# A change to a kernel

A Trainium2 kernel in raw Bass. Each change is traced through the code before it is run; then its result is given, and at the end why.

## The inputs

From the reference program:

~~~python
D_MODEL = 2048
BATCH = 1
SEQ = 256
DEPTH = 1
ATTN_HEAD_DIM = 64
D_ATTN = D_MODEL // 2
N_ATTN_HEADS = D_ATTN // ATTN_HEAD_DIM
ROT_DIM = ATTN_HEAD_DIM // 4
ROPE_THETA = 500000.0
DILATED_PATTERNS = ((128, 1), (512, 4), (2048, 16))
ATTN_BLOCK = 128
SSM_HEAD_DIM = 64
D_SSM = D_MODEL // 2
N_SSM_HEADS = D_SSM // SSM_HEAD_DIM
SSM_GROUPS = 4
SSM_STATE = 128
CONV_WIDTH = 4
SSD_CHUNK = 128
D_CONV = D_SSM + 2 * SSM_GROUPS * SSM_STATE
DT_MIN = 1e-3
DT_MAX = 1e-1
D_MIX = D_ATTN + D_SSM
D_IN = 3 * D_ATTN + D_SSM + D_CONV + N_SSM_HEADS
N_MEM = 256
N_CROSS_HEADS = 4
CROSS_HEAD_DIM = 128
D_CROSS = N_CROSS_HEADS * CROSS_HEAD_DIM
D_FF = 4 * D_MODEL
EPS = 1e-6
PLE_DIM = 256
RMS_EPS = 1e-6
N_HEADS = 16
QK_NOPE_DIM = 128
QK_ROPE_DIM = 64
V_HEAD_DIM = 128
QK_HEAD_DIM = QK_NOPE_DIM + QK_ROPE_DIM
Q_LORA_RANK = 768
KV_LORA_RANK = 512
ROPE_THETA_2 = 10000.0
Q_BLOCK = 128
D_RNN = D_MODEL
RNN_BLOCKS = 16
RNN_BLOCK_DIM = D_RNN // RNN_BLOCKS
LRU_C = 8.0
def setup_inputs(seed=0):
    out = dict(first_inputs(seed))
    for name, value in second_inputs(seed + 1).items():
        if name != "x":
            out[name + "_2"] = value
    return out
def setup_inputs(seed=0):
    import zlib
    import numpy as np
    out = dict(_drawn_inputs(seed))
    spreads = {}
    factors = {'g_q': 4.307,
     'g_k': 3.848,
     'g_attn_out': 3.756,
     'conv_b': 3.072,
     'g_ssm_out': 4.007,
     'g_cross': 8.0,
     'g_mem': 8.0,
     'g_cq': 8.0,
     'g_ck': 8.0,
     'g_mlp': 2.855,
     'b_gate_2': 62.296,
     'q_norm_2': 8.0,
     'kv_norm_2': 5.996,
     'conv_b_2': 41.584,
     'b_rg_a_2': 200.0,
     'b_rg_x_2': 64.0,
     'ple_norm_2': 200.0,
     'w_rg_a_2': 64.0,
     'w_rg_x_2': 7.306,
     'lru_lambda_2': 60.336,
     'ffn_norm_2': 8.0,
     'w_peer_q_2': 4.476,
     'peer_subkeys_2': 4.473,
     'peer_u_2': 4.93,
     'peer_v_2': 4.438,
     'p_2': 6.385,
     'w_ple_gate_2': 8.0,
     'w_ple_proj_2': 6.396}
    for name, (base, spread) in spreads.items():
        noise = np.random.default_rng([zlib.crc32(name.encode()), seed]).standard_normal(out[name].shape)
        drawn = base * np.exp(spread * noise) if base else spread * noise
        out[name] = jnp.asarray(drawn.astype(out[name].dtype))
    for name, factor in factors.items():
        out[name] = (out[name] * factor).astype(out[name].dtype)
    return out
~~~

## The kernel

This version passes the check below. Parts that the changes do not touch are left out, as marked.

~~~python
from contextlib import ExitStack
import numpy as np
import concourse.bass as bass
from concourse import mybir
F32 = mybir.dt.float32
U32 = mybir.dt.uint32
I32 = mybir.dt.int32
R32 = mybir.dt.float32r
ALU = mybir.AluOpType
ACT = mybir.ActivationFunctionType
AXX = mybir.AxisListType.X
NEG = -1e30
EPS = 1e-6
T = 256
# ... lines 15 to 41 left out
class Layer:
# ... lines 43 to 50 left out
    def done(self, c):
        b, j = divmod(c, self.per)
        return self.after(self.unit0 + (b + 1) * self.parts - 1, j)
    def end(self):
        return self.done0 + self.units * self.per
def stream():
    out, u, c, d = {}, 0, 0, 0
    for row in LAYERS:
        a = out[row[0]] = Layer(row, u, c, d)
        u, c, d = u + a.units, c + a.n, a.end()
    return out, u
def counted(items):
    at, out = 0, {}
    for name, n in items:
        out[name] = at
# ... lines 66 to 72 stand in the diff
SQ = counted([("g_mix", 4), ("mem", 4), ("attn", 2), ("ssm", 4), ("g_cross", 16),
              ("g_mlp", 16), ("attn_norm", 16), ("q_norm", 2), ("kv_norm", 1), ("ffn_norm", 16), ("ple_norm", 8),
              ("final", 16)])
HSQ = counted([("rope", 4), ("ck", 1), ("cq", 1)])
NORM = counted([("g_mix", 1), ("mem", 1), ("attn", 1), ("ssm", 4), ("g_cross", 1), ("g_mlp", 1), ("attn_norm", 1),
                ("q_norm", 1), ("kv_norm", 1), ("ffn_norm", 1), ("ple_norm", 1), ("final", 1)])
HEAD, EXP = {"attn": 0, "cross": 16, "mla": 20}, {"attn": 0, "mla": 16}
RXN = {"g_mix": 1, "g_cross": 3, "g_mlp": 4, "attn_norm": 5, "ffn_norm": 6, "ple_norm": 7}
NORMED = counted([(n, 16) for n in ("g_mix", "g_cross", "g_mlp", "attn_norm", "ffn_norm", "ple_norm")])
class Engine:
    def __init__(self, e, own=None):
        self.e, self.own, self.n, self.met, self.last = e, own, 0, {}, None
    def wait_ge(self, sem, n):
        if n > self.met.get(id(sem), 0):
            self.met[id(sem)] = n
            self.e.wait_ge(sem, n)
# ... lines 89 to 91 left out
    def done(self, ins, sig=None):
        if sig is None:
            self.n += 1
            sig = (self.own, self.n)
        ins.then_inc(sig[0], 1)
        self.last = sig
def step(g):
    if g is not None:
        next(g, None)
def drain(g):
    for _ in g:
# ... lines 103 to 113 left out
    for _ in g:
        step(g)
        yield
def build(nc, A, out):
    ctx = ExitStack()
    with ctx:
        def sb(name, shape, dt=F32):
            return ctx.enter_context(nc.sbuf_tensor(name, shape, dt))
        def sem(name):
            return ctx.enter_context(nc.semaphore(name))
        co, ncon = offsets(CONSTS)
        vo, nvec = offsets(VECS)
        L, NUNITS = stream()
        STREAM = [A[n][i] for n, a in L.items() for i in range(a.units)]
        X = sb("X", [128, 16, T])
        with nc.sbuf_tensor("HF", [128, 2, 16 * T], F32) as HF:
            pass
        HS = sb("HS", [128, 2, 16 * T], R32)
        with nc.sbuf_tensor("BIG", [128, 20480], F32) as BIG:
# ... lines 133 to 139 left out
        TMP = sb("TMP", [128, 2, 1024])
        RS = sb("RS", [128, 2, T])
        SM = sb("SM", [128, 512])
        GT = sb("GT", [128, T])
        KEEP = sb("KEEP", [128, 4, T])
        GA = sb("GA", [128, 2, 128])
        RX, CX = KEEP[:, 2, :], KEEP[:, 3, :]
        PS = [ctx.enter_context(nc.psum_tensor(f"ps{i}", [128, 512], F32)) for i in range(8)]
# ... lines 148 to 150 left out
        def score_bank(k):
            return PS[4 + k % 2][:, :]
        def con(name):
            o, n = co[name]
            return CON[:, o:o + n]
        def vec(name, i=0, n=1):
            o = vo[name][0] + i
            return VEC[:, o:o + n]
# ... lines 159 to 170 left out
        mix, hg = [bigr(4096, 16), bigr(8192, 16)], [hs[0], bigr(4096, 16)]
# ... lines 172 to 202 left out
        QP = HF[:, 0, 0:2048].rearrange("p (c t) -> p c t", t=T)
        K2 = HF[:, :, :].rearrange("p a b -> p (a b)")[:, 2048:6144].rearrange("p (c t) -> p c t", t=T)
        V2 = [HF[:, 1, 2048:4096], big(4096, 2048)]
        MP, MPT = [big(6144, 512), big(6656, 512), big(7168, 512)], TMP[:, 0, 0:384]
        HN = big(0, 4096).rearrange("p (i d) -> p i d", i=2)
        SC = big(4096, 4096).rearrange("p (i c n) -> p i c n", i=2, c=16)
# ... lines 209 to 214 stand in the diff
        EX = CS1[:, 0, :].bitcast(U32).rearrange("p (i k) -> p i k", i=2)
        DOT = CS1[:, 1, :].rearrange("p (i k) -> p i k", i=2)
        OUT = chunks(0, 16)
# ... lines 218 to 235 stand in the diff
        s_rg, s_trig, s_mask = sem("w_rg_in"), sem("trig2_in"), sem("mask2_in")
        s_sk, s_p = sem("subkeys_in"), sem("p_in")
        s_row = [sem(f"rows{i}_in") for i in range(5)]
        s_store = [sem(f"out{i}_stored") for i in range(4)]
        s_hi, s_lo, s_mm = sem("unit_high"), sem("unit_low"), sem("products_done")
        s_bank = [sem(f"bank{i}_evacuated") for i in range(3)]
        s_score, s_sfree = sem("score_filled"), [sem(f"score{i}_free") for i in range(2)]
        s_turn, s_tfree = sem("turn_filled"), sem("turn_free")
        s_out, s_ofree = sem("out_filled"), sem("out_free")
        s_square, s_sq, s_nfree = sem("squares_ready"), sem("squares_summed"), sem("norm_free")
        s_nhi, s_nlo, s_rx = sem("normed_high"), sem("normed_low"), sem("rstd_ready")
# ... lines 247 to 259 left out
                                                       sem("rg_exp"), sem("rg_arg"), sem("rg_sqrt"), sem("rg_scanned"))
        s_gelu, s_ym, s_gin, s_gate = sem("y_gelu"), sem("y_gated"), sem("gate_in"), sem("gate_sigmoid")
        s_yhi, s_ys = sem("y_high"), sem("y_cut")
        s_low, s_lowhi, s_lowcut = sem("low_scaled"), sem("low_high"), sem("low_cut")
# ... lines 264 to 270 stand in the diff
        s_ang, s_lin, s_lexp, s_alog = sem("angles_ready"), sem("log1p_in"), sem("log1p_exp"), sem("a_log_exp")
        s_halfhi, s_hsquare, s_hsum = sem("rms_high"), sem("head_squares"), sem("head_squares_summed")
        def rms_groups(nch):
            at, c = [], 0
            while c < nch:
                m = min(1 if c == 0 else 3 if c == 1 else 4, nch - c)
                at.append((c, m))
# ... lines 278 to 282 left out
        def sig_score(k):
            return s_sfree[k % 2], k // 2 + 1
# ... lines 285 to 291 left out
        def sync(e):
            for u in range(NUNITS):
# ... lines 294 to 296 left out
                if u == L["w2_low"].unit0 + 6:
# ... lines 298 to 301 left out
                    e.wait_ge(s_ofree, OUTS["attn"] + 16)
                    e.dma_start(con("mask"), A["mask2"]).then_inc(s_mask, 16)
# ... lines 304 to 312 left out
            for i in range(4):
                e.wait_ge(s_store[i], 16)
        @block.gpsimd
# ... lines 316 to 327 stand in the diff
                                     in_offset=bass.IndirectOffsetOnAxis(ap=EX[:, i, 16 * h + k:16 * h + k + 1], axis=0)
                                     ).then_inc(s_row[slot], 16)
        @block.tensor
        def tensor(e):
            pe = Engine(e)
            xbc, cut, xr, scanned, pq = [0], [False], [0], [0], [0]
            def mm(o, l, r, start, stop):
                return e.matmul(o, l, r, start=start, stop=stop, skip_group_check=True)
            def tr(o, i):
                k = i.shape[0]
                return e.transpose(o, i, con("ident")[0:k, 0:k])
            def bank_done(L, c):
                pe.wait_ge(*sig_bank(L, c))
            def score_free(k):
                if k >= 2:
                    pe.wait_ge(s_sfree[k % 2], k // 2)
# ... lines 344 to 373 left out
            def normed(name):
                def src(k):
                    pe.wait_ge(s_nlo, NORMED[name] + k + 1)
# ... lines 377 to 383 left out
            def ones(n, q, sq, m, first, last):
                if first:
                    pe.wait_ge(s_nfree, n)
                pe.wait_ge(s_square, q + 1)
                for k in range(m):
                    p = mm(norm_bank[:, 0:T], con("ones"), sq[:, k, :], first and k == 0, last and k == m - 1)
                p.then_inc(s_sq, 1)
            def norm_sum(name, j, m=1):
                ones(NORM[name], SQ[name] + j, sq_slot(j * m, m), m, j == 0, (j + 1) * m == 16)
# ... lines 393 to 397 left out
            def norm_end(name):
                for c in range(13, 16):
                    norm_sum(name, c)
            def columns(row, n, t):
                pe.wait_ge(s_rx, n)
                pe.wait_ge(s_tfree, t)
# ... lines 404 to 411 left out
            def head_rstd(nch, per, k, q):
                rows = nch * per
                sel, w = (con("sel2"), 30) if per == 2 else (con("sel1"), 3)
                score_free(k)
                for c in range(nch):
# ... lines 417 to 420 left out
                    if c % 4 == 3:
                        p.then_inc(s_score if c == nch - 1 else s_hsum, 1)
            def norm_rope():
                head_rstd(16, 2, SCORE["rope_rms"], HSQ["rope"])
                yield
                for c in range(16):
# ... lines 427 to 432 left out
                    p.then_inc(s_score, 1)
# ... lines 434 to 436 left out
                    else:
                        pe.wait_ge(*sig_score(k))
                    score_free(k + 1)
                    mm(score_bank(k + 1)[:, 0:T], con("rot1"), QK[:, c, :], True, True).then_inc(s_score, 1)
# ... lines 441 to 449 left out
            def before():
                yield from norm_rope()
                yield from mem_sums()
            def softmax_head(name, h, score, P, PT, causal, vl, lo, rows, ahead=2):
                k = SCORE[name] + h
                score_free(k)
                score(score_bank(k)).then_inc(s_score, 1)
# ... lines 457 to 460 left out
                pe.wait_ge(s_tfree, t)
# ... lines 462 to 465 left out
                pe.wait_ge(s_tfree, t + 1)
                pe.wait_ge(s_ofree, OUTS[name] + h)
# ... lines 468 to 475 left out
            def attn(h):
                c, lo = h // 2, 64 * (h % 2)
                def score(b):
# ... lines 479 to 487 left out
            def ssd_pre():
                for _ in range(4):
                    yield
                for s, src in enumerate((ACS, DT)):
                    pe.wait_ge(s_acs, 1)
                    pe.wait_ge(s_tfree, TURN["acs"] + s)
# ... lines 494 to 497 left out
            def turned(src, t):
                pe.wait_ge(s_tfree, t)
# ... lines 500 to 517 left out
            def ssd_head(h):
# ... lines 519 to 521 left out
                if h % 4 == 0:
# ... lines 523 to 527 left out
                    p.then_inc(s_score, 1)
                k += 1
                score_free(k)
                mm(score_bank(k)[:, 0:T], con("ident")[0:16, h:h + 1].to_broadcast([16, 128]), ACS, True,
                   True).then_inc(s_score, 1)
# ... lines 533 to 535 left out
                pe.wait_ge(s_tfree, t)
                mm(tr_bank[:, 0:64], BT[:, g * 128:g * 128 + 128], XW, True, True).then_inc(s_turn, 1)
                yield
                ob = out_bank[lo:lo + 64, 0:T]
                pe.wait_ge(s_tfree, t + 1)
                pe.wait_ge(s_ofree, OUTS["ssd"] + h)
                mm(ob[:, 0:128], XST[:, 0, h * 64:h * 64 + 64], WW[h % 2][:, 0:128], True, True)
                mm(ob[:, 128:T], XST[:, 1, h * 64:h * 64 + 64], WW[h % 2][:, 128:T], True, False)
                mm(ob[:, 128:T], PV, ECS[h % 3], False, True).then_inc(s_out, 1)
                yield
            def head_norm(name):
# ... lines 547 to 549 left out
                for c in range(4):
                    pe.wait_ge(s_rb, n)
                    score_free(k + 1 + c)
                    mm(score_bank(k + 1 + c)[:, 0:T], con("ident")[0:4, c:c + 1].to_broadcast([4, 128]), SM[0:4, 0:T], True,
                       True).then_inc(s_score, 1)
# ... lines 555 to 611 left out
            def cross(h):
                def score(b):
                    pe.wait_ge(*sig_score(SCORE["cq"] + 4))
# ... lines 615 to 629 left out
            def rglru():
                for c0 in range(0, 16, 4):
# ... lines 632 to 634 left out
                    for c in range(c0, c0 + 4):
# ... lines 636 to 640 left out
                        mm(score_bank(k)[:, T:2 * T], WRG[:, 2048 + c * 128:2048 + c * 128 + 128], XR[:, c, :], True,
                           True).then_inc(s_score, 1)
# ... lines 643 to 658 left out
            def rope2(k, buf):
                score_free(k)
                mm(score_bank(k)[:, 0:T], con("rot2"), buf, True, True).then_inc(s_score, 1)
# ... lines 662 to 677 left out
            def mla(h):
                lo = 64 * (h % 2)
                def score(b):
# ... lines 681 to 690 left out
            drain(pipeline(mla(h) for h in range(16)))
# ... lines 692 to 694 left out
            def rows():
                for _ in range(4):
                    yield
                pe.wait_ge(s_hk, 1)
# ... lines 699 to 704 left out
            def scoring():
                for h in range(8):
# ... lines 707 to 717 left out
                    p.then_inc(s_score, 1)
                    yield
            g_row, g_sc = rows(), scoring()
            def beside():
                while True:
                    step(g_row)
                    step(g_row)
                    step(g_sc)
                    yield
            def evac_pq(c):
                pq[0] = c + 1
# ... lines 729 to 747 stand in the diff
                if c:
                    gated(c - 1)
            dense(L["w2_pg"], cut_by(hg, s_nlo, lambda k: NORMED["ple_norm"] + k + 1), evac_pg)
            gated(15)
        @block.scalar
        def scalar(e):
            s = Engine(e, s_a)
            xbc, cut, xr, scanned, pq = [0], [False], [0], [0], [0]
            def act(o, i, f, sig=None, bias=0.0, scale=1.0, acc=None):
                s.prev()
                if acc is not None:
                    s.done(e.activation(o, i, f, bias=bias, scale=scale, accum_out=acc), sig)
                else:
                    s.done(e.activation(o, i, f, bias=bias, scale=scale), sig)
# ... lines 762 to 764 left out
            def bank_done(L, c):
                s.wait_ge(*sig_bank(L, c))
# ... lines 767 to 782 left out
            def normed_high(name, gain, c, m=1, fresh=None):
                n = NORMED[name]
                for j in range(c, c + m):
                    act(hn_of(name)[0][:, j, :], X[:, j, :], ACT.Identity, (s_nhi, n + j + 1), scale=vec(gain, j))
                if c >= 8:
                    s.wait_ge(s_sq, SQ[name] + (c - 8) // m + 1)
                act(sq_slot(c, m), X[:, c:c + m, :], ACT.Square, (s_square, SQ[name] + c // m + 1))
            def rstd(name, n, groups, dst, div):
                s.wait_ge(s_sq, groups)
# ... lines 792 to 798 stand in the diff
                    normed_high(name, name, c)
                return evac
            def angles():
                e.dma_start(MEM, A["memT"]).then_inc(s_mem, 16)
                for _ in range(6):
# ... lines 804 to 808 left out
            def head_rstd(src, nch, k, q, n, dst, rows):
# ... lines 810 to 813 left out
                s.wait_ge(s_score, k + 1)
# ... lines 815 to 823 left out
            def mem_sums():
                s.wait_ge(s_mem, 16)
                s.wait_ge(s_qkr, 16)
                for j in range(4):
                    if j >= 2:
                        s.wait_ge(s_sq, SQ["mem"] + j - 1)
# ... lines 830 to 835 left out
            def before():
                yield from norm_rope()
                yield from mem_sums()
            def softmax_head(name, h, P, PT, scale, masked, causal, o, lo, rows, ahead=2):
                k, n = SCORE[name] + h, HEAD[name] + h
                s.wait_ge(s_max, n + 1)
                for i in range(2):
                    d = den(h)
                    if masked:
                        act(P[:, i * T:i * T + T], P[:, i * T:i * T + T], ACT.Exp, (s_exp, EXP[name] + h + 1) if i else None,
                            bias=d[:, i:i + 1], acc=d[:, 2 + i:3 + i])
                    else:
                        if h >= 3:
                            s.wait_ge(s_turn, TURN[name] + h - 2)
                        act(P[:, i * T:i * T + T], score_bank(k)[:, i * T:i * T + T], ACT.Exp, sig_score(k) if i else None,
                            bias=d[:, i:i + 1], scale=scale, acc=d[:, 2 + i:3 + i])
# ... lines 852 to 855 left out
                if h:
                    s.wait_ge(s_out, OUTS[name] + h)
                copy(PT[:, 0:w], tr_bank[:, 0:w], (s_tfree, t + 1))
                yield
                s.wait_ge(s_out, OUTS[name] + h + 1)
# ... lines 861 to 887 left out
            def ssd_head(h):
                k, t = SCORE["ssd"] + h + h // 4 + 1, TURN["ssd0"] + h + 2 * (h // 8)
                s.wait_ge(s_seg, h + 1)
                if h >= 3:
                    s.wait_ge(s_out, OUTS["ssd"] + h - 2)
# ... lines 893 to 897 left out
                if h:
                    s.wait_ge(s_out, OUTS["ssd"] + h)
# ... lines 900 to 940 left out
            for i in range(4):
                e.dma_start(X[:, 4 * i:4 * i + 4, :], A["xT"][:, 4 * i:4 * i + 4, :]).then_inc(s_x[i], 16)
# ... lines 943 to 957 left out
            def evac_v(c):
                block, i = divmod(c, 2)
                s.wait_ge(s_mm, L["w_v"].done(c))
                s.wait_ge(s_tfree, TURN["rx"] + 1)
                act(VT[:, i, 256 * block:256 * block + 256], bank(L["w_v"], c)[:, 0:256], ACT.Identity, sig_bank(L["w_v"], c),
                    scale=SM[:, 289 + i:290 + i])
# ... lines 964 to 985 left out
            def evac_cv(c):
                block, i = divmod(c, 2)
                s.wait_ge(s_mm, L["w_cv"].done(c))
                s.wait_ge(s_tfree, TURN["mem"] + 1)
# ... lines 990 to 1026 left out
            def rglru():
                for c0 in range(0, 16, 4):
# ... lines 1029 to 1034 left out
                    for j in range(4):
                        k = SCORE["rglru"] + c0 + j
                        s.wait_ge(s_score, k + 1)
# ... lines 1038 to 1082 left out
            def evac_uq(c):
                s.wait_ge(s_mm, L["w2_uq"].done(c))
                copy(QN[:, c, :] if c < 16 else QP[:, c - 16, :], bank(L["w2_uq"], c)[:, 0:T], sig_bank(L["w2_uq"], c))
            dense(L["w2_uq"], evac_uq)
            def evac_k2(c):
                s.wait_ge(s_mm, L["w2_uk"].done(c))
                copy(K2[:, c, :], bank(L["w2_uk"], c)[:, 0:T], sig_bank(L["w2_uk"], c))
            dense(L["w2_uk"], evac_k2)
            def evac_v2(c):
                block, i = divmod(c, 2)
                s.wait_ge(s_mm, L["w2_uv"].done(c))
# ... lines 1094 to 1096 left out
            def mla(h):
                yield from softmax_head("mla", h, MP[h % 3], MPT, 192.0 ** -0.5, True, True, QN[:, h, :], 0, 128)
            drain(pipeline(mla(h) for h in range(16)))
# ... lines 1100 to 1110 left out
            def rows():
# ... lines 1112 to 1120 left out
            def scoring():
                for h in range(8):
# ... lines 1123 to 1125 left out
                    s.wait_ge(s_score, k + 1)
# ... lines 1127 to 1136 left out
            def evac_pq(c):
                pq[0] = c + 1
            dense(L["w_pq"], evac_pq, beside())
            drain(g_sc)
            s.wait_ge(s_mm, L["w_pq"].end())
            s.wait_ge(s_p, 16)
            copy(pin[0], PTF, (s_phi, 1))
            def evac_pr(c):
# ... lines 1145 to 1160 stand in the diff
                s.wait_ge(s_res, c + 1)
                if c >= 2:
                    s.wait_ge(s_sq, SQ["final"] + c - 1)
                act(tmp(c % 2)[:, 0, :], X[:, c, :], ACT.Square, (s_square, SQ["final"] + c + 1))
            dense(L["w2_pg"], evac_pg)
            rstd("final", 0, SQ["final"] + 16, RS[:, 0, :], 2048)
        @block.vector
        def vector(e):
            v = Engine(e, s_v)
            xbc, cut, xr, scanned, pq, rowed, late = [0], [False], [0], [0], [0], [False], [False]
            found = [0]
# ... lines 1172 to 1177 left out
            def tt(o, a, b, op, sig=None):
                v.prev()
                v.done(e.tensor_tensor(o, a, b, op), sig)
            def stt(o, a, s, b, op0, op1, sig=None):
                v.prev()
                v.done(e.scalar_tensor_tensor(out=o, in0=a, scalar=s, in1=b, op0=op0, op1=op1), sig)
# ... lines 1184 to 1186 left out
            def recip(o, i, sig=None):
                v.prev()
                v.done(e.reciprocal(o, i), sig)
# ... lines 1190 to 1195 left out
            def bank_done(L, c):
                v.wait_ge(*sig_bank(L, c))
# ... lines 1198 to 1212 left out
            def scaled(o, L, c, sig=None, rows=128):
                v.wait_ge(s_mm, L.done(c))
                tt(o, bank(L, c)[0:rows, 0:T], RX[0:rows, :], ALU.mult, sig or sig_bank(L, c))
            def normed_low(name, c):
                n = NORMED[name] + c + 1
                hi, lo = hn_of(name)
                v.wait_ge(s_nhi, n)
                stt(lo[:, c, :], X[:, c, :], vec(name, c), hi[:, c, :].bitcast(F32), ALU.mult, ALU.subtract, (s_nlo, n))
            def norm_end(name):
                normed_low(name, 15)
                v.wait_ge(s_nfree, NORM[name] + 1)
                recip(RX, RX, (s_rx, RXN[name]))
            def add_x(L, c):
                v.wait_ge(s_mm, L.done(c))
# ... lines 1227 to 1256 left out
            def head_rstd(k, dst, n):
                v.wait_ge(*sig_score(k))
                recip(dst, dst, (s_rb, n))
            def norm_rope():
                head_rstd(SCORE["rope_rms"], SM[0:32, 0:T], 1)
                yield
                for c in range(16):
                    k = SCORE["rope"] + 2 * c
                    v.wait_ge(s_score, k + 1)
# ... lines 1266 to 1271 left out
                    v.wait_ge(s_score, k + 2)
# ... lines 1273 to 1277 left out
            def mem_sums():
                for _ in range(4):
                    yield
                v.wait_ge(s_nfree, NORM["mem"] + 1)
# ... lines 1282 to 1286 left out
            def before():
                yield from norm_rope()
                yield from mem_sums()
            def softmax_head(name, h, P, ring, scale, mask, causal, ahead=2):
                k, n, t, d = SCORE[name] + h, HEAD[name] + h, TURN[name] + h, den(h)
                v.wait_ge(s_score, k + 1)
# ... lines 1293 to 1303 left out
                else:
                    v.wait_ge(*sig_score(k))
# ... lines 1306 to 1344 left out
            def ssd_b():
# ... lines 1346 to 1348 left out
                v.wait_ge(s_turn, TURN["bt"] + 1)
# ... lines 1350 to 1360 left out
            def ssd_head(h):
                g, c, lo = h // 4, h // 2, 64 * (h % 2)
                k, E_, W, ecs = SCORE["ssd"] + h + g, EE[h % 2], WW[h % 2], ECS[h % 3]
                if h % 4 == 0:
                    v.wait_ge(s_score, k + 1)
# ... lines 1366 to 1368 left out
                v.wait_ge(s_score, k + 1)
# ... lines 1370 to 1374 left out
                if h:
                    v.wait_ge(s_turn, TURN["ssd0"] + h + 2 * ((h - 1) // 8))
                ts(XW, XST[:, 0, h * 64:h * 64 + 64], E_[:, 127:128], DTT[:, 0, h:h + 1], ALU.mult, ALU.mult)
                if h >= 2:
                    v.wait_ge(s_out, OUTS["ssd"] + h - 1)
# ... lines 1380 to 1386 left out
                v.wait_ge(s_out, OUTS["ssd"] + h + 1)
# ... lines 1388 to 1393 left out
            def head_norm(name, src, g, n):
# ... lines 1395 to 1397 left out
                for c in range(4):
                    v.wait_ge(s_score, k + 2 + c)
# ... lines 1400 to 1402 left out
            def rms_steps(name, n, src, sums, r, gain, half, halves, hi, lo, sem, j0):
                for _ in range(sums):
                    yield
                v.wait_ge(s_nfree, NORM[name] + n + 1)
# ... lines 1407 to 1472 left out
            def evac_ck(c):
                v.wait_ge(s_mm, L["w_ck"].done(c))
                tt(CK[:, c, :], bank(L["w_ck"], c)[:, 0:T], KEEP[:, 0, :], ALU.mult, sig_bank(L["w_ck"], c))
            v.wait_ge(s_ofree, 16)
# ... lines 1477 to 1493 left out
            for half in range(2):
                up, down = L[f"w_up{half}"], L[f"w_down{half}"]
                def evac_up(c):
                    n, buf = 32 * half + c + 1, tmp(c % 2)
                    v.wait_ge(s_mm, up.done(c))
# ... lines 1499 to 1508 left out
            def rglru():
                for c0 in range(0, 16, 4):
# ... lines 1511 to 1514 left out
                    for j in range(4):
                        yield
                        v.wait_ge(*sig_score(SCORE["rglru"] + c0 + j))
# ... lines 1518 to 1551 left out
            def rope2(k, buf, sig):
                rt = TMP[:, 1, 0:T]
                v.wait_ge(s_score, k + 1)
# ... lines 1555 to 1562 left out
            def evac_yo(c):
                v.wait_ge(s_mm, L["w2_rnn_o"].done(c))
# ... lines 1565 to 1576 left out
            def mla(h):
                yield from softmax_head("mla", h, MP[h % 3], 3, 192.0 ** -0.5, con("mask"), True)
            drain(pipeline(mla(h) for h in range(16)))
# ... lines 1580 to 1583 left out
            def evac_ao(c):
                v.wait_ge(s_mm, L["w2_ao"].done(c))
# ... lines 1586 to 1593 left out
            def rows():
# ... lines 1595 to 1602 left out
            def top16(vals, v16, i16):
# ... lines 1604 to 1606 left out
                v.done(e.max_index(i16[:, 0:8], v16[:, 0:8], vals))
                yield
                v.prev()
                v.done(e.match_replace(vals, v16[:, 0:8], vals, -3e38))
                v.prev()
                v.done(e.max(v16[:, 8:16], vals))
                v.prev()
# ... lines 1614 to 1620 stand in the diff
                BV, BI = RT[:, 96:112], RT[:, 112:128].bitcast(U32)
                PI, PF, I12 = RT[:, 128:160].bitcast(U32), RT[:, 160:192], RT[:, 192:224]
                CAND, EQ = RT[:, 256:512], RT[:, 512:1024].rearrange("p (k j) -> p k j", j=16)
                EQ4 = EQ.rearrange("p (a k) j -> p a k j", a=2)
                v.wait_ge(*sig_score(SCORE["score"] + h))
                for half in range(2):
                    yield from top16(SC[:, i, 2 * h + half, :], TOPV[:, half, :], TOPI[:, half, :])
                copy(TOPF, TOPI)
                tt(CAND.rearrange("p (a b) -> p a b", a=16), TOPV[:, 0, :].unsqueeze(2).to_broadcast([128, 16, 16]),
                   TOPV[:, 1, :].unsqueeze(1).to_broadcast([128, 16, 16]), ALU.add)
                yield
# ... lines 1632 to 1641 left out
                total(I12, EQ, ALU.add)
                yield
                stt(I12[:, 0:16], I12[:, 0:16], 128.0, I12[:, 16:32], ALU.mult, ALU.add)
                ts(GA[:, i, 16 * h:16 * h + 16], BV, BV[:, 0:1], None, ALU.subtract)
                copy(EX[:, i, 16 * h:16 * h + 16], I12[:, 0:16], (s_ext, n + 1))
                found[0] = n + 1
            def arrived(q):
# ... lines 1649 to 1702 stand in the diff
                    step(g_row)
                    step(g_row)
                    step(g_ex)
                    yield
            def evac_pq(c):
                if c >= 8:
                    v.wait_ge(s_score, SCORE["score"] + c // 2 - 3)
                scaled(PQ[:, c % 8, :], L["w_pq"], c)
                pq[0] = c + 1
            dense(L["w_pq"], evac_pq, beside())
            late[0] = True
            v.wait_ge(s_phi, 1)
# ... lines 1715 to 1728 stand in the diff
                tt(PRJ[:, c, :], PRJ[:, c, :], GT[:, :], ALU.mult)
                tt(X[:, c, :], X[:, c, :], PRJ[:, c, :], ALU.add, (s_res, c + 1))
            dense(L["w2_pg"], evac_pg)
            v.wait_ge(s_nfree, NORM["final"] + 1)
            recip(RS[:, 0, :], RS[:, 0, :])
            for c in range(16):
                stt(OUT[:, c, :], X[:, c, :], vec("final_norm", c), RS[:, 0, :], ALU.mult, ALU.mult,
# ... lines 1736 to 1774 left out
def kernel(**inp):
# ... lines 1776 to 1833 left out
    vec = {
# ... lines 1835 to 1856 left out
~~~

## The check

Each version is built for the chip and then run in the instruction-level simulator with its race detector on. The run must end, and the outputs must be finite and agree with the reference within bounds. A version can fail by a data race, a semaphore race, a deadlock, NaN or inf, wrong values, a read of memory that it has not written, or a refusal by the build. The simulator fills memory that was never written with NaN and refuses most reads of bytes that still belong to an earlier tile.

## Change 1, to the kernel above

~~~diff
--- before.py
+++ after.py
@@ -66,7 +66,7 @@
         at += n
     return out
 SCORE = counted([("rope_rms", 1), ("rope", 32), ("attn", 16), ("ssd", 20), ("ck", 5), ("cq", 5), ("cross", 4),
-                 ("rglru", 16), ("kr", 1), ("qp", 8), ("mla", 16), ("score", 8), ("acc", 8)])
+                 ("rglru", 16), ("kr", 1), ("qp", 8), ("mla", 16), ("score", 8)])
 TURN = counted([("rx", 1), ("mem", 1), ("acs", 2), ("attn", 16), ("bt", 1), ("xst0", 2), ("ssd0", 8), ("xst4", 2),
                 ("ssd8", 8), ("cross", 4), ("mla", 16), ("rows", 8)])
 OUTS = counted([("attn", 16), ("ssd", 16), ("cross", 4), ("mla", 16)])
@@ -209,6 +209,8 @@
         ACC = HF[:, 1, :].rearrange("p (i d) -> p i d", i=2)
         PQ, SK, HK = chunks(8192, 8), big(10240, 2048), chunks(14336, 16)
         ROWS = [big(12288 + 2048 * i, 2048) for i in range(4)] + [HF[:, 0, 0:2048]]
+        DIAG = [HF[:, 0, 3584 + 128 * i:3712 + 128 * i] for i in range(4)]
+        SQT = [TMP[:, 1, 512 * j:512 * j + 512].rearrange("p (c t) -> p c t", c=4) for j in range(2)]
         PTF = HF[:, 0, 3072:3584].rearrange("p (c t) -> p c t", t=T)
         PRJ = chunks(8192, 16)
         RT = TMP[:, 0, :]
@@ -218,18 +220,27 @@
         def den(h):
             return SM[:, 256 + 8 * (h % 4):264 + 8 * (h % 4)]
         def gates(n):
-            h, i = divmod(n, 2)
-            o = 384 + 2 * (8 * i + h)
+            i, h = divmod(n, 8)
+            o = 384 + 2 * n
             return GA[:, i, 16 * h:16 * h + 16], DOT[:, i, 16 * h:16 * h + 16], SM[:, o:o + 2]
-        gathers = [("u", 0, k) for k in range(16)]
-        for n in range(1, 16):
-            gathers += [("u", n, k) for k in range(16)] + [("v", n - 1, k) for k in range(16)]
-        gathers += [("v", 15, k) for k in range(16)]
-        taken, place, used = {g: q for q, g in enumerate(gathers)}, [], [[] for _ in ROWS]
-        for q in range(len(gathers)):
-            s = q % 4 if q < 32 else (q + 2) % 5
-            place.append((s, len(used[s]) + 1, used[s][-1] if used[s] else None))
-            used[s].append(q)
+        us, vs = [[(x, n, k) for n in range(16) for k in range(16)] for x in ("u", "v")]
+        gathers = []
+        for a in range(256):
+            gathers.append(us[a])
+            while vs and a >= 16 * vs[0][1] + 17 and (256 - len(vs)) * 224 < (a - 31) * 240:
+                gathers.append(vs.pop(0))
+        gathers += vs
+        taken = {g: q for q, g in enumerate(gathers)}
+        def by_vector(g):
+            return g[0] == "u" or g[2] % 4 == 3
+        place, used, turn, seen = [], [[] for _ in ROWS], [], [0, 0]
+        for q, g in enumerate(gathers):
+            b = q % 4 if q < 32 else (q + 2) % 5
+            place.append((b, len(used[b]) + 1, used[b][-1] if used[b] else None))
+            used[b].append(q)
+            seen[by_vector(g)] += 1
+            turn.append(seen[by_vector(g)])
+        HALF0 = taken["v", 7, 15]
         s_con, s_vec, s_pos, s_mem = sem("con_in"), sem("vec_in"), sem("positions_in"), sem("mem_in")
         s_x = [sem(f"x{i}_in") for i in range(4)]
         s_w = [sem(f"raw{i}_in") for i in range(NRAW)]
@@ -264,7 +275,9 @@
         s_kr, s_qp = sem("kr_roped"), sem("qp_roped")
         s_ohi, s_os, s_mixin, s_mixhi, s_mix = (sem("o_high"), sem("o_cut"), sem("mix_in"), sem("mix_high"),
                                                 sem("mix_cut"))
-        s_hk, s_ext, s_used = sem("hk_ready"), sem("experts_found"), sem("rows_used")
+        s_hk, s_ext = sem("hk_ready"), sem("experts_found")
+        s_vused, s_pused, s_diag, s_gates = sem("rows_used_by_vector"), sem("rows_used_by_tensor"), sem("diagonal"), sem("gates")
+        s_acc, s_tb, s_tbf = sem("values_joined"), sem("values_turned"), sem("values_added")
         s_gexp, s_gact = sem("gates_exp"), sem("acts_gelu")
         s_phi, s_pin, s_sig, s_res = sem("p_high"), sem("p_cut"), sem("ple_sigmoid"), sem("ple_added")
         s_pout = sem("out_ready")
@@ -316,12 +329,12 @@
         def gpsimd(e):
             e.wait_ge(s_turn, TURN["rows"] + 8)
             for q, (table, n, k) in enumerate(gathers):
-                h, i = divmod(n, 2)
+                i, h = divmod(n, 8)
                 slot, count, before = place[q]
                 if table == "u" and k == 0:
                     e.wait_ge(s_ext, n + 1)
                 if before is not None:
-                    e.wait_ge(s_used, before + 1)
+                    e.wait_ge(s_vused if by_vector(gathers[before]) else s_pused, turn[before])
                 elif slot == 4:
                     e.wait_ge(s_mm, L["w_pq"].end())
                 e.indirect_dma_start(out=ROWS[slot], out_offset=None, in_=A["peer_" + table],
@@ -729,19 +742,56 @@
             dense(L["w_pq"], normed("ffn_norm"), evac_pq, beside())
             drain(g_sc)
             dense(L["w2_pp"], cut_by(pin, s_pin, lambda k: 1))
-            for j in range(8):
-                k = SCORE["acc"] + j
-                score_free(k)
-                for c in (2 * j, 2 * j + 1):
-                    for i in range(2):
-                        pe.wait_ge(s_used, taken["v", 14 + i, 15] + 1)
-                        p = tr(score_bank(k)[:, c % 2 * T + i * 128:c % 2 * T + i * 128 + 128],
-                               ACC[:, i, c * 128:c * 128 + 128])
-                p.then_inc(s_score, 1)
-                if j >= 3:
-                    norm_sum("ple_norm", j - 3, 2)
-            for j in range(5, 8):
-                norm_sum("ple_norm", j, 2)
+            def value(q, n, k):
+                i, slot, p = n // 8, place[q][0], turn[q]
+                if (n, k) == (0, 0):
+                    pe.wait_ge(s_sfree[0], SCORE["score"] // 2 + 4)
+                    pe.wait_ge(s_sfree[1], SCORE["score"] // 2 + 4)
+                    pe.wait_ge(s_tfree, TURN["rows"] + 8)
+                    pe.wait_ge(s_ofree, OUTS["mla"] + 16)
+                if (n, k) == (8, 0):
+                    for c in (13, 14, 15):
+                        bank_done(L["w2_pp"], c)
+                    pe.wait_ge(s_nfree, NORM["ple_norm"])
+                pe.wait_ge(s_diag, p)
+                pe.wait_ge(s_row[slot], 16 * place[q][1])
+                for b in range(4):
+                    m = mm(PS[4 - 4 * i + b][:, :], DIAG[(p - 1) % 4], ROWS[slot][:, 512 * b:512 * b + 512], n % 8 + k == 0,
+                           n % 8 == 7 and k == 14)
+                m.then_inc(s_pused, 1)
+            def turned_values(i, j):
+                pe.wait_ge(s_acc, 4 * i + 4 if i == 0 else 5 + j)
+                if j >= 2:
+                    pe.wait_ge(s_tbf, 4 * i + j - 1)
+                for c in range(4):
+                    p = tr(PS[4 + j % 2][:, 128 * c:128 * c + 128], ACC[:, i, 512 * j + 128 * c:512 * j + 128 * c + 128])
+                p.then_inc(s_tb, 1)
+            def half_sum(i, j):
+                q = SQ["ple_norm"] + 4 * i + j
+                pe.wait_ge(s_square, q + 1)
+                for c in range(4):
+                    p = mm(PS[7][:, 128 * i:128 * i + 128], con("ones"), SQT[j % 2][:, c, :], j + c == 0, j == 3 and c == 3)
+                p.then_inc(s_sq, 1)
+            for q, (table, n, k) in enumerate(gathers):
+                if not by_vector(gathers[q]):
+                    value(q, n, k)
+                if q == HALF0 + 8:
+                    turned_values(0, 0)
+                    turned_values(0, 1)
+                if q == HALF0 + 16:
+                    turned_values(0, 2)
+                    turned_values(0, 3)
+                    half_sum(0, 0)
+                    half_sum(0, 1)
+                if q == HALF0 + 24:
+                    half_sum(0, 2)
+                    half_sum(0, 3)
+            for j in range(4):
+                turned_values(1, j)
+                if j >= 2:
+                    half_sum(1, j - 2)
+            half_sum(1, 2)
+            half_sum(1, 3)
             def gated(c):
                 ones(NORM["final"], SQ["final"] + c, tmp(c % 2), 1, c == 0, c == 15)
             def evac_pg(c):
@@ -792,7 +842,7 @@
                 act(dst, norm_bank[:, 0:T], ACT.Sqrt, (s_nfree, NORM[name] + n + 1), bias=con("eps"), scale=1.0 / div)
             def norm_end(name):
                 s.wait_ge(s_nlo, NORMED[name] + 16)
-                rstd(name, 0, SQ[name] + (4 if name == "g_mix" else 8 if name == "ple_norm" else 16), RX, 2048)
+                rstd(name, 0, SQ[name] + (4 if name == "g_mix" else 16), RX, 2048)
             def residual(name, L, war=None):
                 def evac(c):
                     bank_done(L, c)
@@ -1145,16 +1195,35 @@
                 s.wait_ge(s_mm, L["w2_pp"].done(c))
                 copy(PRJ[:, c, :], bank(L["w2_pp"], c)[:, 0:T], sig_bank(L["w2_pp"], c))
             dense(L["w2_pp"], evac_pr)
-            for n in range(16):
+            def half_square(i, j):
+                s.wait_ge(s_tbf, 4 * i + j + 1)
+                if j >= 2:
+                    s.wait_ge(s_sq, SQ["ple_norm"] + 4 * i + j - 1)
+                act(SQT[j % 2], X[:, 4 * j:4 * j + 4, 128 * i:128 * i + 128], ACT.Square,
+                    (s_square, SQ["ple_norm"] + 4 * i + j + 1))
+            for q, (table, n, k) in enumerate(gathers):
                 g, d, r = gates(n)
-                s.wait_ge(s_ext, n + 1)
-                act(g, g, ACT.Exp, (s_gexp, n + 1), acc=r[:, 0:1])
-                s.wait_ge(s_used, taken["u", n, 15] + 1)
-                act(d, d, ACT.Gelu_apprx_tanh, (s_gact, n + 1))
-            for j in range(8):
-                s.wait_ge(*sig_score(SCORE["acc"] + j))
-                normed_high("ple_norm", "ple_norm", 2 * j, 2)
-            norm_end("ple_norm")
+                if table == "u" and k == 15:
+                    s.wait_ge(s_ext, n + 1)
+                    act(g, g, ACT.Exp, (s_gexp, n + 1), acc=r[:, 0:1])
+                    s.wait_ge(s_vused, turn[q])
+                    act(d, d, ACT.Gelu_apprx_tanh, (s_gact, n + 1))
+                if not by_vector(gathers[q]):
+                    s.wait_ge(s_gates, n + 1)
+                    if turn[q] > 4:
+                        s.wait_ge(s_pused, turn[q] - 4)
+                    act(DIAG[(turn[q] - 1) % 4], con("ident"), ACT.Identity, (s_diag, turn[q]), scale=g[:, k:k + 1])
+                if q in (HALF0 + 12, HALF0 + 20):
+                    for j in range(2):
+                        half_square(0, j + 2 * (q == HALF0 + 20))
+            for j in range(4):
+                half_square(1, j)
+                for c in range(4 * j, 4 * j + 4):
+                    act(hg[0][:, c, :], X[:, c, :], ACT.Identity, (s_nhi, NORMED["ple_norm"] + c + 1),
+                        scale=vec("ple_norm", c))
+            s.wait_ge(s_nlo, NORMED["ple_norm"] + 16)
+            s.wait_ge(s_sq, SQ["ple_norm"] + 8)
+            act(RX, PS[7][:, 0:T], ACT.Sqrt, (s_nfree, NORM["ple_norm"] + 1), bias=con("eps"), scale=1.0 / 2048)
             def evac_pg(c):
                 bank_done(L["w2_pg"], c)
                 act(GT[:, :], GT[:, :], ACT.Sigmoid, (s_sig, c + 1))
@@ -1614,7 +1683,7 @@
                 v.done(e.max_index(i16[:, 8:16], v16[:, 8:16], vals))
                 yield
             def route(n):
-                h, i = divmod(n, 2)
+                i, h = divmod(n, 8)
                 TOPV = RT[:, 0:32].rearrange("p (c k) -> p c k", k=16)
                 TOPI = RT[:, 32:64].bitcast(U32).rearrange("p (c k) -> p c k", k=16)
                 TOPF = RT[:, 64:96].rearrange("p (c k) -> p c k", k=16)
@@ -1649,54 +1718,67 @@
                 slot, count, _ = place[q]
                 v.wait_ge(s_row[slot], 16 * count)
                 v.prev()
-                return ROWS[slot], (s_used, q + 1)
-            def dot(n, k):
-                h, i = divmod(n, 2)
-                row, sig = arrived(taken["u", n, k])
+                return ROWS[slot], (s_vused, turn[q])
+            def dot(q, n, k):
+                i, h = divmod(n, 8)
+                row, sig = arrived(q)
                 v.done(e.tensor_tensor_reduce(row, row, HN[:, i, :], 1.0, 0.0, ALU.mult, ALU.add,
                                               DOT[:, i, 16 * h + k:16 * h + k + 1]), sig)
-            def values(n):
-                h, i = divmod(n, 2)
+            def gated(n):
                 g, d, r = gates(n)
                 v.wait_ge(s_gexp, n + 1)
                 recip(r[:, 1:2], r[:, 0:1])
                 v.wait_ge(s_gact, n + 1)
-                stt(g, g, r[:, 1:2], d, ALU.mult, ALU.mult)
-                for k in range(16):
-                    row, sig = arrived(taken["v", n, k])
-                    c = GA[:, i, 16 * h + k:16 * h + k + 1]
-                    if h == 0 and k == 0:
-                        v.done(e.tensor_scalar(ACC[:, i, :], row, c, None, ALU.mult), sig)
-                    else:
-                        v.done(e.scalar_tensor_tensor(out=ACC[:, i, :], in0=row, scalar=c, in1=ACC[:, i, :], op0=ALU.mult,
-                                                      op1=ALU.add), sig)
-                    yield
+                stt(g, g, r[:, 1:2], d, ALU.mult, ALU.mult, (s_gates, n + 1))
+            def value(q, n, k):
+                i, h = divmod(n, 8)
+                row, sig = arrived(q)
+                c = GA[:, i, 16 * h + k:16 * h + k + 1]
+                if h == 0 and k == 3:
+                    v.done(e.tensor_scalar(ACC[:, i, :], row, c, None, ALU.mult), sig)
+                else:
+                    v.done(e.scalar_tensor_tensor(out=ACC[:, i, :], in0=row, scalar=c, in1=ACC[:, i, :], op0=ALU.mult,
+                                                  op1=ALU.add), sig)
+            def joined(i, b):
+                v.wait_ge(s_pused, turn[taken["v", 8 * i + 7, 14]])
+                o = ACC[:, i, 512 * b:512 * b + 512]
+                tt(o, o, PS[4 - 4 * i + b][:, :], ALU.add, (s_acc, 4 * i + b + 1))
+            def added(i, j):
+                v.wait_ge(s_tb, 4 * i + j + 1)
+                x = X[:, 4 * j:4 * j + 4, 128 * i:128 * i + 128]
+                tt(x, x, PS[4 + j % 2][:, :].rearrange("p (c t) -> p c t", c=4), ALU.add, (s_tbf, 4 * i + j + 1))
             def chain():
                 for n in range(16):
                     yield from route(n)
             def experts():
-                routes, ready = chain(), []
+                routes, gate_at = chain(), {}
+                for n in range(16):
+                    gate_at[max(taken["u", n, 15] + 3, 32) if n < 15 else taken["u", 15, 15] + 1] = n
                 while not rowed[0]:
                     yield
-                for n in range(16):
-                    while found[0] <= n:
-                        if pq[0] < n // 2 * 2 + 2:
+                for q, (table, n, k) in enumerate(gathers):
+                    if q in gate_at:
+                        while not late[0]:
                             yield
-                        else:
-                            step(routes)
-                    for k in range(16):
-                        dot(n, k)
-                        if not late[0] or k % 2 or k == 0:
-                            step(routes)
+                        gated(gate_at[q])
+                    if table == "u":
+                        while found[0] <= n:
+                            if pq[0] < n % 8 * 2 + 2:
+                                yield
+                            else:
+                                step(routes)
+                        dot(q, n, k)
+                        step(routes)
+                    elif by_vector(gathers[q]):
+                        value(q, n, k)
+                    if q == HALF0 + 4:
+                        for b in range(4):
+                            joined(0, b)
+                    if q in (HALF0 + 12, HALF0 + 20):
+                        for j in range(2):
+                            added(0, j + 2 * (q == HALF0 + 20))
+                    if by_vector(gathers[q]):
                         yield
-                    while late[0] and ready:
-                        for j, _ in enumerate(values(ready.pop(0))):
-                            if j % 2:
-                                step(routes)
-                            yield
-                    ready.append(n)
-                for n in ready:
-                    yield from values(n)
             g_row, g_ex = rows(), experts()
             def beside():
                 while True:
@@ -1715,14 +1797,16 @@
             tt(pin[1], PTF, pin[0].bitcast(F32), ALU.subtract, (s_pin, 1))
             dense(L["w2_pp"])
             drain(g_ex)
-            for j in range(8):
-                v.wait_ge(s_score, SCORE["acc"] + j + 1)
-                tt(X[:, 2 * j:2 * j + 2, :], X[:, 2 * j:2 * j + 2, :],
-                   score_bank(SCORE["acc"] + j).rearrange("p (c t) -> p c t", t=T), ALU.add, sig_score(SCORE["acc"] + j))
-                for c in (2 * j - 1, 2 * j):
-                    if c >= 0:
+            for b in range(4):
+                joined(1, b)
+            for j in range(5):
+                if j < 4:
+                    added(1, j)
+                if j:
+                    for c in range(4 * j - 4, 4 * j):
                         normed_low("ple_norm", c)
-            norm_end("ple_norm")
+            v.wait_ge(s_nfree, NORM["ple_norm"] + 1)
+            recip(RX, RX, (s_rx, RXN["ple_norm"]))
             def evac_pg(c):
                 scaled(GT[:, :], L["w2_pg"], c)
                 v.wait_ge(s_sig, c + 1)
~~~

### Trace

1. Hunks in order.
- SCORE loses "acc".
- DIAG takes four 128-column slots in HF[:,0,3584:4096]; SQT takes two 512-column halves of TMP[:,1].
- `gates` maps n to (i,h)=divmod(n,8), with the SM offset at 384+2n.
- `gathers` is rebuilt; `turn`, `by_vector` and HALF0 are new.
- s_used splits into s_vused and s_pused; s_diag, s_gates, s_acc, s_tb and s_tbf are added.
- gpsimd takes its slot-reuse wait from either used counter.
- TensorE gets diagonal matmuls into PS[4..7] (half 0) and PS[0..3] (half 1), then transposes and sums of squares in PS[7].
- ScalarE writes DIAG, squares, hi parts and RX.
- VectorE keeps the dots and the value rows with k%4==3, joins PSUM into ACC and adds into X.

2. Gather order. For a<32 only u rows are emitted, q=0..31. At a=32 the test `0 < 240` pops v(0,0) at q=33; `224 < 240` pops v(0,1) at q=34; `448 < 240` stops. At a=33, 448<480 pops one. At a=255 the bound is count*224 < 53760, so 240 are popped and n=15 is left for `gathers += vs`. All 512 appear once. Slots: q=31 gives 3, q=32 gives 34%5=4, q=33 gives 0 with before=28, q=37 gives 4 with before=32. Reuse distance is about five.

3. Can a slot be overwritten early? gpsimd waits `s_vused if by_vector(gathers[before]) else s_pused, turn[before]`. VectorE increments s_vused once per u or k%4==3 row in q order; TensorE increments s_pused once per other row, on the last of its four matmuls. The Trainium skill's TensorE page says matmuls complete in program order, so that increment covers all four reads. s_row[slot] has one gather in flight, since the next waits for consumption.

4. Gates before use. gate_at is 32 for n=0, 34 for n=1, then taken+3. v(n,0) needs a>=16n+17, two u rows after u(n,15), so it sits at taken+3 or later; v(0,0) is at 33. For n=15 the gate is at taken+1, and v(15,0) is no earlier. `gated` runs before `value` at one q. It needs s_gact n+1, which ScalarE issues at the earlier position u(n,15). Keys are distinct and increasing, so s_gates counts n in order.

5. Cycle by position q? ScalarE at u(n,15) waits s_ext and s_vused of that same dot; VectorE's dot needs only a row. DIAG at q waits s_gates from a position ≤q and s_pused turn-4. TensorE at q waits s_diag at q. Every dependency points to an earlier or same position, with no loop inside one q.

6. Half 0 tail. VectorE at HALF0+4 joins after s_pused of v(7,14), an earlier position. TensorE at +8 transposes j=0,1 after s_acc 4. VectorE at +12 adds them (s_tb 1,2). ScalarE at +12 squares (s_tbf 1,2). TensorE at +16 does j=2,3 (s_tbf 1,2) and sums 0,1. VectorE at +20 adds 2,3; ScalarE at +20 waits s_sq SQ+1, SQ+2; TensorE at +24 sums 2,3. All resolve forward.

7. Half 1 tail. TensorE: turned 0, 1, 2, sum 0, turned 3, sum 1, then sums 2, 3. turned(1,2) needs s_tbf 5 from added(1,0). ScalarE's half_square(1,2) needs s_sq SQ+5 from sum(1,0), which is after turned(1,2) and needs only square SQ+5. VectorE's normed_low(0) needs s_nhi, issued after half_square(1,0). No cycle.

8. half_square(1,0) overwrites SQT[0] with no s_sq wait, since j<2. Could sum(0,2) still be reading? It waits s_tbf 5, from added(1,0), from s_tb 5, incremented by a TensorE transpose issued after sum(0,2). In-order completion on TensorE orders it.

9. PSUM. Score is at 1+32+16+20+5+5+4+16+1+8+16=124, so k runs 124..131 and both sfree counters end at 66 = 124//2+4, as waited. tr and out banks are covered by s_tfree and s_ofree. The bank map (lines 148-150) is left out; the half 1 waits on the last three w2_pp evacuations and s_nfree 13 fit PS[0..3]. The half 0 accumulation starts once per bank with n%8+k==0, and only one group is open per bank. In PS[7], the start of sum(1,0) clears bits over the bank, but the PSUM page says it clears bits and not data; columns 0:128 are finished, so they survive for the Sqrt read. Transposes into PS[4], PS[5] wait s_acc 4, after all four joins. turned(1,0) reuses PS[4] of (0,2): s_acc 5 is issued on VectorE after added(0,2).

10. SBUF overlaps. HS seems to alias HF, so hg[0] chunks 14,15 are DIAG and 0..7 ROWS[4]. The hi writes follow s_tbf 5, hence s_acc 5, hence the last s_pused; all row and diagonal reads are done. DIAG's first write follows ScalarE's whole w2_pp evacuation, so neither the ffn hi operand nor pin can still be needed. ACC is initialised at h==0, k==3, the first vector row of each half. SQT is in TMP[:,1] while RT stays in TMP[:,0]. The final Square on tmp comes after `s_sq, SQ["ple_norm"] + 8`.

11. Operands and values. DIAG and ROWS are fp32, N=512 is one bank; DIAG is symmetric, so the product is row times the token's gate. VectorE takes one PSUM input in joined and added. The transposed layout [d, 4 x 128 tokens] matches X[:,4j:4j+4,128i:...]. v k=0..2 mod 4 on TensorE plus k=3 on VectorE cover all 16. Names are all defined before use.

12. Route order. Route n now needs head n%8 rather than n//2. `chain` enters route(n+1), with its `sig_score` wait, in the very step that finds n, while the guard only tests pq >= n%8*2+2. Could VectorE wait for score 1 before it evacuates PQ 2 and 3? Route 0 begins at pq=2 and takes several steps (two per top16, three top16 calls, and others). A hang needs fewer than two evacuations in that span. The pace of `dense` against `beside` is left out, so this stays a possible deadlock, not a shown one. After `late` no such wait remains.

13. SQ and NORM. SQ["ple_norm"] stays at 8 slots, filled by 4i+j. s_nfree reaches 14 through the RX Sqrt, which VectorE and the final `ones` expect. The sync engine's waits do not name the removed scores in the printed lines.

14. Weighing: no printed line gives a race, wrong value or certain deadlock. The residual risk is the earlier score wait of step 12. The riskiest new access is the unguarded SQT reuse across halves, closed by s_tbf and s_tb in TensorE order. The forecast is a pass.

Verdict before the run: it passes the check (chance of passing: 75 in 100).

### Result

The version deadlocked.

~~~text
DeadlockException: Deadlock detected!
simulate(): machine quiescent with 40 timeline(s) still parked — deadlock:
  core 0 I-1488: parked on SemWait { wait: SyncWait { sync_type: semaphore, id: 128, ant_name: Some("unit_low"), wait_mode: sem_ge_imm, wait_value: Some(712), wait_reg: None }, receive_overhead_ns: 0 }
  core 0 I-1631: parked on SemWait { wait: SyncWait { sync_type: semaphore, id: 197, ant_name: Some("rows_used_by_vector"), wait_mode: sem_ge_imm, wait_value: Some(1), wait_reg: None }, receive_overhead_ns: 8 }
  core 0 I-23008: parked on SemWait { wait: SyncWait { sync_type: semaphore, id: 128, ant_name: Some("unit_low"), wait_mode: sem_ge_imm, wait_value: Some(712), wait_reg: None }, receive_overhead_ns: 29 }
~~~

## Trying a fix

Step 12's fault, likely: VectorE's own parked line is not printed, but `rows_used_by_vector` still short of 1 puts it before its first dot, and `unit_low` 712 is a cut VectorE owes. Route 1 must wait until `late`, when no cut is owed to `w_pq`.

~~~diff
--- before.py
+++ after.py
@@ -1750,4 +1750,6 @@
             def chain():
                 for n in range(16):
+                    while n and not late[0]:
+                        yield
                     yield from route(n)
             def experts():
@@ -1764,5 +1766,5 @@
                     if table == "u":
                         while found[0] <= n:
-                            if pq[0] < n % 8 * 2 + 2:
+                            if pq[0] < 2 or n and not late[0]:
                                 yield
                             else:
~~~

Only route 0 now runs beside `w_pq`, with the guard it had before. Later routes start once VectorE has cut and evacuated all of `w_pq`, and TensorE drains its scores without it. The changed guard yields while the chain is held, so the build cannot spin. PQ reuse depends on scores, not routes. A race or wrong value in the new PSUM tail, never reached by the failed run, remains the main risk. Chance of passing: 72 in 100.

The patched version passed the check.

The pass bears out the cause as far as the simulator goes; the patched version was not run on a chip. The cycle is cured with more order than needed. "Route 1 must wait until `late`" is too strong: its score wait needs only the VectorE work that TensorE meets before score 1, which is the evacuations of PQ chunks 2 and 3 and any cut owed to products ahead of that score. Routes 1 to 15 may no longer run beside `w_pq`; a test of `pq[0]` at `route`'s score wait is another place, and whether it covers those cuts rests on left-out lines. That VectorE owes `unit_low` 712 rests on left-out lines. The printed lines place VectorE without it: the wait for `rows_used_by_vector` 1 is gpsimd's at q=4, behind its passed wait for `s_ext` 1 and its gather of row 0, so route 0 had ended and the first dot had not, and the score wait of route(1) stands between them. Neither hunk was tested alone.

## Why change 1 failed

A score wait on VectorE has to stand behind all the VectorE work that the score depends on, the evacuations of its head's PQ chunks among it. `divmod(n, 2)` kept head 0 for route(1), and route(2) came through steps taken with dots that yielded; how many steps a route takes is partly left out. A chip would hang too (not run): the Trainium skill's PSUM page calls VectorE's queue strict FIFO, and its page on hangs lists unsatisfiable waits.

The trace in hindsight. Step 12 found the right wait and saw that the guard tests only route n, then set the danger aside: "Route 0 begins at pq=2 and takes several steps". It assumed that each step leaves room for PQ evacuations. In the printed loop, `if pq[0] < n % 8 * 2 + 2:` leads to `yield` and `else:` to `step(routes)`. Only the first branch returns to `beside`, so from pq 2 or 3 no evacuation can come between, whatever the pace of `dense`.

Step 5's "VectorE's dot needs only a row" is false, since the first dot stands behind that score wait on VectorE. Its "Every dependency points to an earlier or same position" covered gathers, gates and diagonals but left out the wait that route(n+1) places before dot(n,0). Step 14 then said that no printed line gives a certain deadlock and ranked SQT reuse as the riskiest access. The patched version keeps the SQT reuse as it was and passes.

To carry over. When a reordering changes which iteration first needs a new producer, follow the generator past its last yield into the next item, and count the producer's instructions issued between steps. A loop that steps without yielding issues none, so a semaphore wait inside it can stand, on an in-order queue, ahead of work that its signal depends on.
